# A change to a kernel

A Trainium2 kernel in Tile. Each change is traced through the code before it is run; then its result is given, and at the end why.

## The inputs

From the reference program:

~~~python
D_MODEL = 2048
BATCH = 1
SEQ = 256
DEPTH = 2
DEC_BATCH = 8
DEC_SEQ = 8
PAST_LEN = 1024
PAGE_SIZE = 128
N_META = 16
N_MIXERS = 2
N_HGRN_LAYERS = (DEPTH + 1) // 2
N_SWA_LAYERS = DEPTH // 2
HGRN_EXPAND = 128
HGRN_WIDTH = D_MODEL
HGRN_HEADS = HGRN_WIDTH // HGRN_EXPAND
HGRN_DK = HGRN_EXPAND
HGRN_DV = HGRN_WIDTH // HGRN_HEADS
HGRN_CHUNK = 64
SWA_HEAD_DIM = 64
SWA_Q_HEADS = D_MODEL // SWA_HEAD_DIM
SWA_KV_HEADS = SWA_Q_HEADS // 8
SWA_GROUP = SWA_Q_HEADS // SWA_KV_HEADS
SWA_WIDTH = SWA_Q_HEADS * SWA_HEAD_DIM
SWA_KV_WIDTH = SWA_KV_HEADS * SWA_HEAD_DIM
SWA_SCALE = SWA_HEAD_DIM ** -0.5
WINDOW = 128
SWA_BLOCK = 128
DEEPNORM_ALPHA = (2.0 * DEPTH) ** 0.25
DEEPNORM_BETA = (8.0 * DEPTH) ** -0.25
LN_EPS = 1e-5
RMS_EPS = 1e-6
kernel_name = 'hybrid_hgrn2_swa_sink_deepnorm_step'
_drawn_inputs = setup_inputs
def setup_inputs(seed: int = 0) -> dict:
    key = jax.random.key(seed)
    ks = jax.random.split(key, 16)
    nrm = jax.random.normal
    f32 = jnp.float32
    swa_in_width = 2 * SWA_WIDTH + 2 * SWA_KV_WIDTH
    return {
        'x_prompt': nrm(ks[0], (BATCH, SEQ, D_MODEL), f32),
        'x_sample': nrm(ks[1], (DEC_BATCH, DEC_SEQ, D_MODEL), f32),
        'state_hgrn': 0.5 * nrm(ks[2], (N_HGRN_LAYERS, DEC_BATCH, HGRN_HEADS, HGRN_DK, HGRN_DV), f32),
        'cache_swa_k': nrm(ks[3], (N_SWA_LAYERS, DEC_BATCH, WINDOW, SWA_KV_HEADS, SWA_HEAD_DIM), f32),
        'cache_swa_v': nrm(ks[4], (N_SWA_LAYERS, DEC_BATCH, WINDOW, SWA_KV_HEADS, SWA_HEAD_DIM), f32),
        'meta_tokens': nrm(ks[5], (N_META, D_MODEL), f32),
        'hgrn_w_in': nrm(ks[6], (N_HGRN_LAYERS, D_MODEL, 4 * HGRN_WIDTH), f32) * D_MODEL ** -0.5,
        'hgrn_lb_logits': 0.1 * nrm(ks[7], (DEPTH + 1, HGRN_WIDTH), f32),
        'hgrn_norm_w': 1.0 + 0.02 * nrm(ks[8], (N_HGRN_LAYERS, HGRN_HEADS, HGRN_DV), f32),
        'hgrn_w_out': nrm(ks[9], (N_HGRN_LAYERS, HGRN_WIDTH, D_MODEL), f32) * (HGRN_WIDTH ** -0.5 * DEEPNORM_BETA),
        'swa_w_in': nrm(ks[10], (N_SWA_LAYERS, D_MODEL, swa_in_width), f32) * D_MODEL ** -0.5,
        'swa_sinks': 0.5 * nrm(ks[11], (N_SWA_LAYERS, SWA_Q_HEADS), f32),
        'swa_w_out': nrm(ks[12], (N_SWA_LAYERS, SWA_WIDTH, D_MODEL), f32) * (SWA_WIDTH ** -0.5 * DEEPNORM_BETA),
        'ln_g': 1.0 + 0.02 * nrm(ks[13], (DEPTH, D_MODEL), f32),
        'ln_b': 0.02 * nrm(ks[14], (DEPTH, D_MODEL), f32),
    }
def setup_inputs(seed=0):
    import zlib
    import numpy as np
    out = dict(_drawn_inputs(seed))
    spreads = {}
    factors = {}
    for name, (base, spread) in spreads.items():
        noise = np.random.default_rng([zlib.crc32(name.encode()), seed]).standard_normal(out[name].shape)
        drawn = base * np.exp(spread * noise) if base else spread * noise
        out[name] = __import__('jax').numpy.asarray(drawn.astype(out[name].dtype))
    for name, factor in factors.items():
        out[name] = (out[name] * factor).astype(out[name].dtype)
    return out
~~~

## The kernel

This version passes the check below. Parts that the changes do not touch are left out, as marked.

~~~python
import math
from contextlib import ExitStack
import numpy as np
import concourse.bass as bass
import concourse.tile as tile
from concourse import mybir
from concourse.masks import make_identity
F32 = mybir.dt.float32
F32R = mybir.dt.float32r
U8 = mybir.dt.uint8
AF = mybir.ActivationFunctionType
ALU = mybir.AluOpType
AX = mybir.AxisListType
PSUM = bass.MemoryType.PSUM
P = 128
D = 2048
KT = D // P
# ... lines 18 to 22 left out
TY = T - TM
# ... lines 24 to 27 left out
KC = 4
NKC = KT // KC
BIG = 1e30
def level_masks():
# ... lines 32 to 66 left out
                            else:
                                ok = s // 8 == c // 8
                    m[p, 480 + blk * 128 + j * 32 + c] = ok
# ... lines 70 to 77 stand in the diff
    dist = (i + 16) - a
    f[:, 8:152] = np.where((dist >= 0) & (dist < 128), 0.0, -BIG)
    b = np.arange(256)[None, :]
# ... lines 81 to 85 left out
    for q in range(2):
        kb, kt = np.divmod(np.arange(64)[None, :], 8)
        f[:, 536 + 64 * q:600 + 64 * q] = np.where((kb == 4 * q + i // 32) & (kt <= t), 0.0, -BIG)
    return f
class Stream:
# ... lines 91 to 100 left out
    def add(self, tiles, kouter=False, last_first=True):
# ... lines 102 to 110 left out
    def spawn(self, g):
        self.side.append([self.tick, g])
    def raw(self, n, eng=None):
        e = self.e
        while self.nr < min(n, len(self.cseq)):
            t, kc = self.cseq[self.nr]
            rk = t.get("rk", 2)
            if kc % rk == 0:
                r = t.get("pool", e.wraw).tile([P, rk * KC, P], F32, tag="raw", name=f"raw_{t['name']}_{kc}")
                src = t["w"][kc * KC * P:(kc + rk) * KC * P, t["col"]:t["col"] + P].rearrange("(k p) c -> p k c", p=P)
# ... lines 121 to 124 left out
    def conv_hi(self, n):
        e = self.e
        while self.nh < min(n, len(self.cseq)):
            t, kc = self.cseq[self.nh]
            self.raw(self.nh + 1)
            hi = e.wcv.tile([P, KC, P], F32R, tag="whi", name=f"whi_{t['name']}_{kc}")
# ... lines 131 to 133 left out
    def conv(self, n):
        e = self.e
        while self.nc < min(n, len(self.cseq)):
            t, kc = self.cseq[self.nc]
            self.conv_hi(self.nc + 1)
            lo = e.wcv.tile([P, KC, P], F32R, tag="wlo", name=f"wlo_{t['name']}_{kc}")
            hi = t.pop(("hi", kc))
            e.nc.vector.tensor_tensor(lo, t.pop(("raw", kc)), hi.bitcast(F32), op=ALU.subtract)
# ... lines 142 to 157 left out
    def run(self):
        e = self.e
        nc = e.nc
        while self.i < len(self.seq):
# ... lines 162 to 166 left out
            if "ps" not in t:
                bank, tag = t.get("bank", (e.pj, "pj"))
# ... lines 169 to 174 left out
            hi, lo = t.pop(("hl", kc))
            for kk in range(KC):
# ... lines 177 to 180 left out
                first, last = t["done"] == 1, t["done"] == KT
# ... lines 182 to 192 left out
def hybrid_trunk(tc, x_prompt, x_sample, state_hgrn, cache_k, cache_v, meta, w_in0, lb_logits, norm_w, w_out0,
# ... lines 194 to 200 left out
    with es:
        es.enter_context(tc.manual_schedule())
        pool = lambda name, bufs=1, **kw: es.enter_context(tc.tile_pool(name=name, bufs=bufs, **kw))
        cp = pool("const")
# ... lines 205 to 213 stand in the diff
            return mm.tile([P, 512], F32, tag="mm", name=name)
        xh = [xp.tile([P, TX], F32R, tag=f"xh{k}", name=f"xh{k}") for k in range(KT)]
# ... lines 216 to 222 stand in the diff
        nc.vector.memset(mhalf, -0.5)
        st = Stream(e)
        def split(hi, lo, src):
            nc.scalar.copy(hi, src)
            nc.vector.tensor_tensor(lo, src, hi.bitcast(F32), op=ALU.subtract)
# ... lines 228 to 234 left out
        hp1 = hes.enter_context(tc.tile_pool(name="hg1", bufs=1))
        hp = hes.enter_context(tc.tile_pool(name="hg2", bufs=2))
# ... lines 237 to 239 left out
        def tile_of(name, col, w, hi, lo, epi, t0=0, n=T):
            return {"name": name, "col": col, "w": w, "xh": hi, "xl": lo, "epi": epi, "t0": t0, "n": n}
        xc = {}
        def load_x(c0, n):
            t = xin.tile([P, 3, n * P], F32, tag=f"xin{c0}", name=f"xin{c0}")
            cs = slice(c0 * P, (c0 + n) * P)
# ... lines 246 to 250 left out
        def trans_x(k):
            t = xc[k]
            ps = pm(f"xT{k}")
            nc.tensor.transpose(ps[:, 80:208], t[:, 0, :], ident)
            nc.tensor.transpose(ps[:, 208:336], t[:, 1, :], ident)
            nc.tensor.transpose(ps[:, 0:80], t[0:80, 2, :], ident[0:80, 0:80])
            nc.scalar.copy(xh[k][:, 0:NP], ps[:, NS:T])
            nc.scalar.copy(xh[k][:, NP:T], ps[:, 0:NS])
            nc.vector.tensor_tensor(xl[k][:, 0:NP], ps[:, NS:T], xh[k][:, 0:NP].bitcast(F32), op=ALU.subtract)
            nc.vector.tensor_tensor(xl[k][:, NP:T], ps[:, 0:NS], xh[k][:, NP:T].bitcast(F32), op=ALU.subtract)
# ... lines 261 to 267 stand in the diff
            nc.tensor.matmul(pw[:, 0:128], ones, ones, start=True, stop=True)
        ready = {}
        hd = {}
        one = {}
        for nm, w in (("f", 384), ("qp", 448), ("iT", 384), ("at", 3 * 132), ("a32", 96), ("sq0", 256),
                      ("sq1", 256), ("qi0", 177), ("qi1", 177), ("w64", 64)):
            one[nm] = hp1.tile([P, w], F32, tag=nm, name=nm)
            nc.gpsimd.memset(one[nm], 1.0 if nm == "w64" else 0.0)
        kx, qx = [], []
        for q in range(1, 4):
# ... lines 278 to 299 stand in the diff
        e3 = ct("e3", [P, 48])
        mx = ct("mx", [P, H])
        nw = tv[:, 48:64]
        lng = [tv[:, 64:80], tv[:, 80:96]]
        lnb = [tv[:, 96:112], tv[:, 112:128]]
        def prologue():
            trans_x(3)
            yield 8
            for k in range(KC, KT):
                trans_x(k)
                yield 2 if k < 2 * KC - 1 else 4
                if k == 5:
# ... lines 312 to 316 left out
                    nc.gpsimd.dma_start(mkf[:, 0:864], masks)
                    nc.gpsimd.dma_start(cst, consts)
                if k == 12:
                    ps = pm("tv_ps")
                    nc.tensor.transpose(ps[:, :P], vecs, ident)
                    nc.vector.tensor_copy(tv, ps[:, :P])
                    nc.vector.tensor_tensor(mx, tv[:, 0:16], tv[:, 16:32], op=ALU.max)
                    nc.vector.tensor_tensor(mx, mx, tv[:, 32:48], op=ALU.max)
# ... lines 325 to 333 stand in the diff
                    nc.vector.tensor_tensor(mx, e3[:, 0:16], e3[:, 16:32], op=ALU.add)
                    nc.vector.tensor_tensor(mx, mx, e3[:, 32:48], op=ALU.add)
                    nc.vector.reciprocal(mx, mx)
                    nc.vector.tensor_tensor(lb, e3[:, 0:16], mx, op=ALU.mult)
                    nc.vector.tensor_scalar(oml, lb, -1.0, 1.0, op0=ALU.mult, op1=ALU.add)
            e.DC = 7
            while st.nc < 12:
                yield 0
            nc.vector.tensor_copy(mk, mkf[:, 0:864])
            xes.close()
            open_oh()
        def padded(dst, src, func):
            func(dst[:, 0:288], src[:, 0:288])
            func(dst[:, 288:384].rearrange("p (j w) -> p j w", w=32)[:, :, 0:16],
                 src[:, 288:336].rearrange("p (j w) -> p j w", w=16))
# ... lines 349 to 352 left out
        def epi_f(h):
            def epi(ps):
# ... lines 355 to 357 left out
                kr = hp.tile([P, 384], F32, tag="kr", name=f"kr{h}")
                d["kr"] = kr
                def chain():
                    yield 2
                    nc.vector.tensor_scalar(f, f, oml[:, h:h + 1], lb[:, h:h + 1], op0=ALU.mult, op1=ALU.add)
                    nc.vector.tensor_scalar(kr, f, -1.0, 1.0, op0=ALU.mult, op1=ALU.add)
                st.spawn(chain())
            return epi
        def epi_q(h):
            def epi(ps):
                d = head_state(h)
                padded(d["qp"], ps, lambda o, i: nc.scalar.copy(o, i))
                st.spawn(head_chain(h))
            return epi
        def epi_i(h):
# ... lines 373 to 388 stand in the diff
                d = head_state(h)
                sg = hp.tile([P, T], F32, tag="sg", name=f"sg{h}")
# ... lines 391 to 395 left out
                def chain():
                    yield 2
                    nc.vector.tensor_tensor(sg, sg, ps, op=ALU.mult)
                    ready["g", h] = True
                st.spawn(chain())
# ... lines 401 to 424 left out
        tails = {}
# ... lines 426 to 428 left out
        def head_chain(h):
            d = head_state(h)
            kr, qp, a32, sq, qi = d["kr"], d["qp"], d["a32"], d["sq"], d["qi"]
            at = d["at"].rearrange("p (b w) -> p b w", b=3)
            kk = [kr] + kx
            qq = [qp] + qx
            def level(pl, o, li, wide=True):
                k, q = kk[min(li, 3)], qq[min(li, 3)]
                for blk in range(3):
                    for j in range(4 if blk < 2 or wide else 1):
                        c = blk * 128 + j * 32
                        nc.tensor.matmul(pl[32 * j:32 * j + 32, o + blk * 32:o + blk * 32 + 32], k[:, c:c + 32],
                                         q[:, c:c + 32], start=True, stop=True, tile_position=(0, 32 * j),
                                         skip_group_check=True)
# ... lines 443 to 456 left out
            k8, q8 = kk[3], qq[3]
            fs = hp.tile([P, 8], F32, tag="fs", name=f"fs{h}")
            t8 = tot[8]
            nc.gpsimd.tensor_copy(fs[:, 0:2], t8[:, 34:36])
            nc.gpsimd.tensor_copy(fs[:, 2:8].rearrange("p (j s) -> p j s", s=2),
                                  t8[:, 36:48].rearrange("p (j s) -> p j s", s=4)[:, :, 0:2])
            w64 = d["w64"]
            nc.gpsimd.tensor_copy(w64.rearrange("p (b t) -> p b t", t=8)[:, :, 7], fs)
# ... lines 465 to 467 left out
            for s in range(2):
                nc.gpsimd.tensor_tensor(sq[:, 64:256].rearrange("p (j w) -> p j w", w=64)[:, :, 40 * s:40 * s + 8],
# ... lines 470 to 479 stand in the diff
            adv(h - 1)
            adv(h - 2)
            yield 1
            update(k8, q8, 8, t8, 272)
# ... lines 484 to 486 left out
            for li in range(4):
                pick(pa, 96 * li, li)
            adv(h - 1)
            yield 2
            t16 = tot[16][:, 16:17]
            update(k8, q8, 16, tot[16], 256, kk[1], qq[1])
            tot[32] = total(h, 16, tot[16], 256)
            nc.vector.tensor_scalar(qq[1][:, 271:272], q8[:, 271:272], t16, None, op0=ALU.mult)
# ... lines 495 to 499 left out
            t128 = hp.tile([P, 2], F32, tag="t128", name=f"t128_{h}")
            nc.vector.tensor_tensor(t128[:, 0:1], t64[:, 2:3], t64[:, 3:4], op=ALU.mult)
# ... lines 502 to 504 left out
            nc.vector.tensor_tensor(halves(kr, 0, 64, 256), halves(k64, 0, 64, 256),
                                    t64.rearrange("p (b two) -> p b two", two=2)[:, :, 1:2].to_broadcast([P, 2, 64]),
                                    op=ALU.mult)
# ... lines 508 to 514 stand in the diff
            pb = lv.tile([P, 512], F32, tag="lv", name=f"lv{h}_b")
            d["pb"] = pb
            level(pb, 0, 4, wide=False)
            for blk in range(2):
                for a in range(2):
                    c = blk * 128 + 64 * a
                    nc.tensor.matmul(pb[64 * a:64 * a + 32, 96 + blk * 32:128 + blk * 32], kk[1][:, c:c + 32],
                                     qq[1][:, c + 31:c + 63], start=True, stop=True, tile_position=(0, 64 * a),
                                     skip_group_check=True)
                for a in range(2):
                    c = blk * 128
                    nc.tensor.matmul(pb[32 * a:32 * a + 32, 160 + 64 * blk:224 + 64 * blk],
                                     kk[2][:, c + 32 * a:c + 32 * a + 32], qq[2][:, c + 63:c + 127], start=True,
                                     stop=True, tile_position=(0, 32 * a), skip_group_check=True)
# ... lines 529 to 542 stand in the diff
                nc.scalar.copy(at[64 * a:64 * a + 32, 0:2, 64 * a + 32:64 * a + 64],
                               pb[64 * a:64 * a + 32, 96:160].rearrange("p (b w) -> p b w", b=2))
            nc.scalar.copy(at[0:64, 0:2, 64:128], pb[0:64, 160:288].rearrange("p (b w) -> p b w", b=2))
            for blk in range(3):
                o = 1 if blk < 2 else 0
                nc.vector.copy_predicated(
                    at[:, blk, o:o + 128].rearrange("p (j w) -> p j w", w=32),
                    mk[:, 480 + blk * 128:608 + blk * 128].rearrange("p (j w) -> p j w", w=32),
                    a32[:, blk * 32:blk * 32 + 32].unsqueeze(1).to_broadcast([P, 4, 32]))
            V = hp1.tile([P, 3, P], F32, tag="V", name=f"V{h}")
# ... lines 553 to 571 stand in the diff
                yield 2
                adv(h - 1)
                return
# ... lines 575 to 585 left out
            adv(h)
            yield 3
            adv(h)
# ... lines 589 to 619 stand in the diff
            for s in range(2):
                for j in range(4):
                    b = 2 * j + s
                    nc.tensor.matmul(po[32 * j:32 * j + 32, 256:384], sq[:, 32 * b:32 * b + 32], s0[:, b, :],
                                     start=s == 0, stop=False, tile_position=(0, 32 * j), skip_group_check=True)
            for j, c in ((0, 145), (1, 128)):
                nc.tensor.matmul(po[32 * j:32 * j + 32, 256:384], qi[:, c:c + 32], S[:, 1, :], start=False,
                                 stop=False, tile_position=(0, 32 * j), skip_group_check=True)
            for j in (2, 3, 0, 1):
                nc.tensor.matmul(po[32 * j:32 * j + 32, 256:384], at[:, 2, 32 * j:32 * j + 32], V[:, 2, :],
                                 start=False, stop=True, tile_position=(0, 32 * j), skip_group_check=True)
            nc.tensor.matmul(po[:, 128:256], at[:, 1, 0:128], V[:, 1, :], start=True, stop=False,
                             skip_group_check=True)
            nc.tensor.matmul(po[:, 128:256], qi[:, 0:128], S[:, 0, :], start=False, stop=True, skip_group_check=True)
            nc.tensor.matmul(po[:, 0:128], at[:, 0, 0:128], V[:, 0, :], start=True, stop=True, skip_group_check=True)
# ... lines 635 to 646 left out
            pt = hd[h + 1]["pb"] if h < H - 1 else pm(f"pt{h}")
            for j in range(3):
                nc.tensor.transpose(pt[:, j * P:(j + 1) * P], osc[:, j, :], ident)
            yield
            og = hp1.tile([P, T], F32, tag="og", name=f"og{h}")
# ... lines 652 to 659 left out
            split(oh[h], ol[h], og)
        tiles = {}
        for h in range(H):
# ... lines 663 to 668 stand in the diff
            t["pool"] = wst
        st.add(first, kouter=True)
        st.add([tiles[nm, h] for h in range(1, H) for nm in "fqig"])
        st.raw(1, nc.scalar)
# ... lines 673 to 675 left out
        st.raw(4)
        load_x(4, 4)
        st.raw(8)
        load_x(8, 4)
        st.raw(10)
        load_x(12, 4)
        st.conv(1)
# ... lines 683 to 694 left out
        def epi_z(j):
            def epi(ps):
                if "z2" not in zst:
                    st.drain()
                    hes.close()
                    zp = zes.enter_context(tc.tile_pool(name="z", bufs=1))
                    zst["z2"] = zes.enter_context(tc.tile_pool(name="z2", bufs=2))
# ... lines 702 to 705 left out
        def z_chain(j, ps):
# ... lines 707 to 711 left out
            nc.vector.scalar_tensor_tensor(z, xl[j][:, 0:T].bitcast(F32), ALPHA, z, op0=ALU.mult, op1=ALU.add)
# ... lines 713 to 719 left out
            else:
                dl = zst["z2"].tile([P, T], F32, tag="dl", name=f"dl{j}")
                nc.vector.tensor_tensor(dl, z, mean, op=ALU.subtract)
                nc.vector.scalar_tensor_tensor(mean, dl, 1.0 / (j + 1), mean, op0=ALU.mult, op1=ALU.add)
                nc.scalar.activation(dl, dl, AF.Square, scale=math.sqrt(j / (j + 1.0)))
            nc.vector.tensor_tensor(xl[j], zg, xh[j].bitcast(F32), op=ALU.subtract)
            if j > 0:
                yield 1
                (nc.gpsimd if j < KT - 1 else nc.vector).tensor_tensor(m2, m2, dl, op=ALU.add)
            if j == KT - 1:
                yield from ln_stats()
        zt = [tile_of(f"z{j}", j * P, w_out0[0], oh, ol, epi_z(j)) for j in range(KT)]
        st.add(zt[:3], kouter=True)
        st.add(zt[3:])
        def ln_stats():
            mean, m2 = zst["mean"], zst["m2"]
            yield 6
            ps = pm("ln_mean")
# ... lines 738 to 741 left out
            nc.vector.tensor_tensor(dev, mean, nmb, op=ALU.add)
            nc.scalar.activation(dev, dev, AF.Square, scale=4.0)
            nc.vector.tensor_tensor(m2, m2, dev, op=ALU.add)
            yield 4
            pv = pm("ln_var")
            blks = ((0, 128), (128, 128), (256, 80))
            for j, (o, n) in enumerate(blks):
                nc.tensor.matmul(pv[0:n, j:j + 1], m2[:, o:o + n], ones[:, 0:1], start=True, stop=True,
                                 skip_group_check=True)
            rs = ct("ln_rs", [P, 3])
# ... lines 752 to 757 left out
            for j, (o, n) in enumerate(blks):
                dgs.append(zst["z2"].tile([P, P], F32, tag=f"dg{j}", name=f"dg{j}", bufs=1))
# ... lines 760 to 762 left out
            for j, (o, n) in enumerate(blks):
                nc.tensor.matmul(pb[:, o:o + n], ones[0:n, :], dgs[j][0:n, 0:n], start=True, stop=True,
                                 skip_group_check=True)
            yield 1
            nc.scalar.copy(rbc, pb[:, :T])
        def unfold(dst, ps, n0, n, name, eng=None):
# ... lines 769 to 808 left out
        def epi_k(i):
            def epi(ps):
                if i == 0:
                    st.drain()
# ... lines 813 to 817 left out
                def chain():
                    yield from unfold(kT, ps, 0, T, f"k{i}")
                    nc.sync.dma_start(ksw[64:128, :], kT[0:64, :])
                    nc.sync.dma_start(ksw[0:64, :], kT[64:128, :])
                    yield 2
                    pt = pm(f"kt{i}")
                    nc.tensor.transpose(pt[:, 0:128], kT[:, 144:272], ident)
                    nc.tensor.transpose(pt[0:64, 128:256], kT[:, 272:336], ident)
                    def spread(src, u, half):
                        q, r = 2 * i + u, slice(64 * half, 64 * half + 64)
                        split(L["kzh", q][r, :], L["kzl", q][r, :], src[r, 0:NP])
                        nc.gpsimd.tensor_copy(L["knz", q][r, :], src[r, NP:T])
                    spread(kT, 0, 0)
                    spread(kT, 1, 1)
                    yield 1
                    cs = slice(128 * i, 128 * i + 128)
                    nc.scalar.copy(L["km2"][:, cs], pt[:, 0:128])
                    nc.scalar.copy(L["ks"][:, cs], pt[0:64, 128:256])
                    if i == 1:
                        out_cache(kp_out, ks_out, cache_k, L["km2"], L["ks"])
                    yield 8
                    spread(ksw, 0, 1)
                    spread(ksw, 1, 0)
# ... lines 841 to 848 left out
        def epi_v(i):
            def epi(ps):
                vT = L["ap"].tile([P, T], F32, tag="kT", name=f"vT{i}")
                def chain():
                    yield from unfold(vT, ps, 0, T, f"v{i}")
                    pt = pm(f"vt{i}")
                    nc.tensor.transpose(pt[:, 0:128], vT[:, 16:144], ident)
                    nc.tensor.transpose(pt[:, 128:256], vT[:, 144:272], ident)
                    nc.tensor.transpose(pt[0:16, 256:384], vT[:, 0:16], ident)
                    v2 = L["ap"].tile([P, P], F32, tag="v2", name=f"v2_{i}", bufs=1)
                    nc.vector.tensor_copy(v2.rearrange("p (u t) -> p u t", u=2),
                                          vT[:, 272:336].unsqueeze(1).to_broadcast([P, 2, 64]))
                    nc.tensor.transpose(pt[:, 384:512], v2, ident)
                    yield 1
                    cs = slice(128 * i, 128 * i + 128)
                    nc.scalar.copy(L["vm1"][:, cs], pt[:, 0:128])
                    nc.scalar.copy(L["vm2"][:, cs], pt[:, 128:256])
                    nc.scalar.copy(L["vm0"][0:16, cs], pt[0:16, 256:384])
                    for u in range(2):
                        nc.scalar.copy(L["vs"][64 * u:64 * u + 64, u, cs], pt[64 * u:64 * u + 64, 384:512])
                    if i == 1:
                        out_cache(vp_out, vs_out, cache_v, L["vm2"], L["vs"][:, 0])
                    yield 1
# ... lines 872 to 922 left out
        def visit(n, qq=None):
# ... lines 924 to 929 left out
            if n < KT:
                qh, ql = qq
                kh, kl = L["kzh", n // 4], L["kzl", n // 4]
                pa = [lv.tile([P, 512], F32, tag="lv", name=f"s{c}{n}") for c in "ab"]
                for o, w, t0, k0 in ((0, 144, 0, 0), (144, 256, 128, 16)):
                    for i, (a, b) in enumerate(((ql, kh), (qh, kl), (qh, kh))):
                        for h in range(2):
                            r = halves2[h]
                            nc.tensor.matmul(pa[h][:, o:o + w], a[r, t0:t0 + 128], b[r, k0:k0 + w], start=i == 0,
                                             stop=i == 2, tile_position=(64 * h, 0), skip_group_check=True)
            j = n - 1
            if 0 <= j < KT:
                sm = L["p", j]
                p1, p2 = pm(f"p1_{j}"), pm(f"p2_{j}")
                for h in range(2):
                    nc.tensor.transpose(p1[:, 256 * h:256 * h + 128], sm[:, h, 16:144], ident)
                    nc.tensor.transpose(p1[:, 256 * h + 128:256 * h + 256], sm[:, h, 144:272], ident)
                for h in range(2):
                    nc.tensor.transpose(p2[:, 128 * h:128 * h + 128], sm[:, h, 272:400], ident)
                    nc.tensor.transpose(p2[0:16, 256 + 128 * h:384 + 128 * h], sm[:, h, 0:16], ident)
            px = None
# ... lines 951 to 957 stand in the diff
                            nc.tensor.transpose(px[:, 128 * i:128 * i + 128], cd[:, i].rearrange("p h d -> p (h d)"),
                                                ident)
                    else:
                        for i in range(3):
                            nc.tensor.transpose(px[:, 128 * i:128 * i + 128],
                                                L["sp", q, u][:, 128 * i:128 * i + 128], ident)
            po = None
            j2 = n - 2
            if j2 >= 0:
                po = pm(f"ao{j2}")
            if 0 <= j2 < KT:
                vs = slice(64 * (j2 // 4), 64 * (j2 // 4) + 64)
                t1, t2 = L["t1", j2], L["t2", j2 % 2]
                for v, t, c0, o, w in (("vm1", t1, 0, 0, 256), ("vm2", t2, 0, 128, 128), ("vm0", t2, 256, 0, 128)):
                    for h in range(2):
                        nc.tensor.matmul(po[halves2[h], o:o + w], L[v][:, vs], t[:, c0 + w * h:c0 + w * h + w],
                                         start=v == "vm1", stop=v != "vm1", tile_position=(0, 64 * h),
                                         skip_group_check=True)
# ... lines 976 to 1038 left out
        def sample_scores(q, u):
            ap = L["ap"]
            knz, qs = L["knz", q], L["qs", q]
            ps = [lv.tile([P, 512], F32, tag="lv", name=f"ss{c}{q}_{u}") for c in "ab"]
            for own in range(2):
                for i in range(4):
                    for h in range(2):
                        r = halves2[h]
                        o, w = ((0, 64)[h], 128) if not own else ((128, 0)[h], 64)
                        nc.tensor.matmul(ps[h][32 * i:32 * i + 32, o:o + w], qs[r, 4 * u + i],
                                         knz[r, :] if own else L["kzs", u][r, i], start=True, stop=True,
                                         tile_position=(64 * h, 32 * i), skip_group_check=True)
# ... lines 1051 to 1063 left out
        def epi_gg(j):
            def epi(ps):
                g = L["gp"].tile([P, TY], F32, tag="g", name=f"g1_{j}")
                def chain():
                    yield from unfold(g, ps, TM, TY, f"g{j}", eng=nc.gpsimd)
                    while L["att"]:
                        yield 0
                    if "oh1" not in L:
                        aes.close()
                        op1 = les.enter_context(tc.tile_pool(name="ohl1", bufs=1))
                        L["gs"] = res.enter_context(tc.tile_pool(name="gs", bufs=2, side="right"))
                        L["oh1"] = [op1.tile([P, TY], F32R, tag=f"ph{k}", name=f"ph{k}") for k in range(KT)]
                        L["ol1"] = [op1.tile([P, TY], F32R, tag=f"pl{k}", name=f"pl{k}") for k in range(KT)]
                    sg = L["gs"].tile([P, TY], F32, tag="gsig", name=f"gsig{j}")
                    nc.scalar.activation(sg, g, AF.Sigmoid)
                    nc.vector.tensor_tensor(g, g, L["oT"][:, j, :], op=ALU.mult)
                    yield 2
                    nc.vector.tensor_tensor(g, g, sg, op=ALU.mult)
                    split(L["oh1"][j], L["ol1"][j], g)
                    for nm, k in (("xh", "oh1"), ("xl", "ol1")):
                        gated[nm] = L[k]
                    L["ngate"] += 1
# ... lines 1086 to 1090 left out
        Y = {}
# ... lines 1092 to 1109 left out
        def open_y():
            res.close()
            yp = yes.enter_context(tc.tile_pool(name="y", bufs=1))
            Y["p2"] = yes.enter_context(tc.tile_pool(name="y2", bufs=3))
# ... lines 1114 to 1122 left out
        def epi_y(j):
            def epi(ps):
                while "z" not in Y:
                    st.step()
                def chain():
                    yield 1 + 4 * j if j < 3 else 1
                    z = Y["p2"].tile([P, 3 * P], F32, tag="z1", name=f"z1_{j}")
                    r = Y["r", j]
                    nc.vector.scalar_tensor_tensor(z[:, 0:256], r[:, 0:256], ALPHA, ps[:, 0:256], op0=ALU.mult,
                                                   op1=ALU.add)
                    nc.vector.scalar_tensor_tensor(z[:, 256:384].rearrange("p (u t) -> p u t", u=2),
                                                   r[:, 256:320].unsqueeze(1).to_broadcast([P, 2, 64]), ALPHA,
                                                   ps[:, 256:320].unsqueeze(1).to_broadcast([P, 2, 64]),
                                                   op0=ALU.mult, op1=ALU.add)
                    Y["n"] += 1
                    yield 2
                    pt = pm(f"yt{j}")
                    for b in range(3):
                        nc.tensor.transpose(pt[:, 128 * b:128 * b + 128], z[:, 128 * b:128 * b + 128], ident)
                    yield 1
                    for b in range(3):
                        o = Y["bn"][:, b, j, :] if j < KT - 1 else Y["ag"][:, b, 3:9]
                        nc.vector.bn_stats(o, pt[:, 128 * b:128 * b + 128])
                    if j == KT - 2:
                        ag = Y["ag"]
                        nc.gpsimd.memset(ag[:, :, 0:1], 128.0 * (KT - 1))
                        for b in range(3):
                            nc.vector.bn_aggr(ag[:, b, 1:3], Y["bn"][:, b, 0:KT - 1].rearrange("p c s -> p (c s)"))
                        nc.vector.tensor_scalar(ag[:, :, 2:3], ag[:, :, 2:3], 128.0 * (KT - 1), LN_EPS * D,
                                                op0=ALU.mult, op1=ALU.add)
                    if j == KT - 1:
                        stats()
                    cs = slice(128 * j, 128 * j + 128)
                    nc.vector.tensor_tensor(Y["z"][:, :, cs], pt[:, 0:256].rearrange("p (b f) -> p b f", b=2),
                                            Y["g"][:, cs].unsqueeze(1).to_broadcast([P, 2, P]), op=ALU.mult)
                    h, c = divmod(j, 8)
                    hs = slice(64 * h, 64 * h + 64)
                    nc.vector.tensor_tensor(Y["zs"][hs, 128 * c:128 * c + 128], pt[hs, 256:384], Y["g"][hs, cs],
                                            op=ALU.mult)
                st.spawn(chain())
            return epi
        def gb_parts():
# ... lines 1165 to 1172 left out
            S, M = Y["S"], Y["M"]
# ... lines 1174 to 1182 left out
            for c in range(4):
                cs = slice(512 * c, 512 * c + 512)
                hi = Y["p2"].tile([96, 512], F32R, tag="gbh", name=f"gbh{c}", bufs=1)
# ... lines 1186 to 1190 left out
        def stats():
            M, S = Y["M"], Y["S"]
# ... lines 1193 to 1204 left out
            nc.vector.scalar_tensor_tensor(z0, Y["g"][:, 0:512], nm[:, 0:1], z0, op0=ALU.mult, op1=ALU.add)
            Sv = S.rearrange("p (b c) -> p b c", b=3)[:, :, 0:10].rearrange("p b (u c) -> p b u c", u=2)
            rb = rstd.unsqueeze(2).to_broadcast([P, 3, 2])
# ... lines 1208 to 1210 left out
            nc.vector.tensor_tensor(Sv[:, :, :, 1], nmx, Sv[:, :, :, 0].bitcast(F32), op=ALU.subtract)
            pS = pm("pS")
            nc.tensor.transpose(pS[0:96, 0:128], S.bitcast(F32), ident)
# ... lines 1214 to 1216 left out
            nc.vector.scalar_tensor_tensor(z0, z0, rstd[:, 0:1], Y["b"], op0=ALU.mult, op1=ALU.add)
            nc.sync.dma_start(y_prompt[0, 0:128, 0:512], z0)
        def final_norm():
            rstd, SL = Y["rstd"], Y["SL"]
# ... lines 1221 to 1227 stand in the diff
            R = []
            for i, (b, c) in enumerate(todo):
                R.append(pools[i][0].tile([P, 512], F32, tag=pools[i][1], name=f"R{i}"))
                n = 5 if b < 2 else 10
                nc.tensor.matmul(R[i], SL[32 * b:32 * b + n, :], Y["gb"][32 * b:32 * b + n, 512 * c:512 * c + 512],
                                 start=True, stop=True, tile_position=(32 * b, 0))
            late = []
            for i, (b, c) in enumerate(todo):
                zz = part(b, c)
                if b == 1 and c:
                    r = Y["g"][:, 512 * c:512 * c + 512]
                    nc.scalar.copy(r, R[i])
                    nc.gpsimd.tensor_tensor(zz, zz, r, op=ALU.add)
                    late.append((c, zz))
                    continue
                nc.vector.scalar_tensor_tensor(zz, zz, rstd[:, b:b + 1], R[i], op0=ALU.mult, op1=ALU.add)
# ... lines 1244 to 1256 left out
        st.add(kt[:1], last_first=False)
        st.add(kt[1:] + vt + qt + gt)
        yt = [tile_of(f"y{j}", j * P, w_out1[0], None, None, epi_y(j), 0, TY) for j in range(KT)]
        def before_y(kc):
            while not gated:
                st.step()
            if "n" not in Y:
                Y["n"] = 0
                Y["p1"] = yes.enter_context(tc.tile_pool(name="y1", bufs=4))
                st.spawn(residuals())
                st.spawn(opening())
# ... lines 1268 to 1273 stand in the diff
        st.drain()
        final_norm()
        yes.close()
# ... lines 1277 to 1286 left out
def kernel(**inputs):
# ... lines 1288 to 1293 left out
    for name, a in vals:
        arrays[f"in_{name}_dram"] = a
        args.append(nc.dram_tensor(f"in_{name}_dram", a.shape, mybir.dt.from_np(a.dtype), kind="ExternalInput").ap())
    for i, (shape, dtype) in enumerate(_OUTS):
        dt = mybir.dt.from_np(np.dtype(dtype))
        args.append(nc.dram_tensor(f"out_{i}_dram", shape, dt, kind="ExternalOutput").ap())
# ... lines 1300 to 1303 left out
~~~

## The check

Each version is built for the chip and then run in the instruction-level simulator with its race detector on. The run must end, and the outputs must be finite and agree with the reference within bounds. A version can fail by a data race, a semaphore race, a deadlock, NaN or inf, wrong values, a read of memory that it has not written, or a refusal by the build. The simulator fills memory that was never written with NaN and refuses most reads of bytes that still belong to an earlier tile. Tile gives a tile its slot at its first write; tiles of one tag take their slots in the order in which the code first writes them, while other ready work may be reordered; a deadlock over slots is found when the kernel is built.

## Change 1, to the kernel above

~~~diff
--- before.py
+++ after.py
@@ -70,8 +70,11 @@
     return m
 def constants():
     f = np.zeros((P, 664), np.float32)
-    for row in range(16, 112):
-        f[row, (row - 16) % 32 // 8] = 1.0
+    for row in range(P):
+        g, r = divmod(row, 32)
+        c = r // 8 - 1 if g == 0 else r // 8 + 1
+        if c < 3:
+            f[row, max(c, 0)] = 1.0
     f[[2, 4, 34, 36, 66, 68, 71, 73], 4] = -1.0
     i = np.arange(P)[:, None]
     a = np.arange(144)[None, :]
@@ -205,9 +208,9 @@
         xp = pool("xhl")
         e.wraw = pool("wraw", 4)
         e.wcv = pool("wcv", 10)
-        e.pj = pool("pj", 3, space=PSUM)
+        e.pj = pool("pj", 2, space=PSUM)
         lv = pool("lv", 2, space=PSUM)
-        mm = pool("mm", 3, space=PSUM)
+        mm = pool("mm", 4, space=PSUM)
         def ct(name, shape, dt=F32):
             return cp.tile(shape, dt, tag=name, name=name)
         def pm(name):
@@ -216,7 +219,6 @@
         xl = [xp.tile([P, TX], F32R, tag=f"xl{k}", name=f"xl{k}") for k in range(KT)]
         ident = ct("ident", [P, P])
         make_identity(nc, ident)
-        identr = ct("identr", [P, P], F32R)
         ones = ct("ones", [P, P])
         nc.vector.memset(ones, 1.0)
         mhalf = ct("mhalf", [P, 4])
@@ -261,7 +263,7 @@
         warm = ct("warm", [P, 1])
         vecs = ct("vecs", [P, P])
         mk = ct("mk", [P, 5 * 96 + 384], U8)
-        mkf = hp1.tile([P, 1024], F32, tag="vm", name="mkf")
+        mkf = hp1.tile([P, 864], F32, tag="mkf", name="mkf")
         cst = ct("cst", [P, 664])
         pw = pm("pw")
         for _ in range(8):
@@ -278,22 +280,6 @@
             for l, nm, w in ((kx, "kx", 384), (qx, "qx", 448)):
                 l.append(hp1.tile([P, w], F32, tag=f"{nm}{q}", name=f"{nm}{q}"))
                 nc.gpsimd.memset(l[-1], 0.0)
-        zero = one["at"]
-        K2 = hp1.tile([P, P], F32, tag="K2", name="K2")
-        nc.gpsimd.memset(K2, 0.0)
-        kS = hp1.tile([P, 2, 112], F32R, tag="kS", name="kS")
-        vS = hp1.tile([P, 2, 112], F32R, tag="vS", name="vS")
-        def hi_parts(dst, src, places):
-            for u, view in ((0, src[:, 272:304].rearrange("p (j c) -> p j c", j=2)),
-                            (1, src[:, 320:384].rearrange("p (j w) -> p j w", w=32)[:, :, 0:16])):
-                for o in places:
-                    nc.scalar.copy(dst[:, u, o:o + 32].rearrange("p (j c) -> p j c", j=2), view)
-        def lo_parts(dst, src, o):
-            for u, view in ((0, src[:, 272:304].rearrange("p (j c) -> p j c", j=2)),
-                            (1, src[:, 320:384].rearrange("p (j w) -> p j w", w=32)[:, :, 0:16])):
-                nc.vector.tensor_tensor(dst[:, u, o:o + 32].rearrange("p (j c) -> p j c", j=2), view,
-                                        dst[:, u, 16:48].bitcast(F32).rearrange("p (j c) -> p j c", j=2),
-                                        op=ALU.subtract)
         tv = ct("tv", [P, P])
         lb = ct("lb", [P, H])
         oml = ct("oml", [P, H])
@@ -325,9 +311,6 @@
                     for j in range(3):
                         nc.vector.tensor_tensor(e3[:, j * 16:j * 16 + 16], tv[:, j * 16:j * 16 + 16], mx,
                                                 op=ALU.subtract)
-                    nc.scalar.copy(identr, ident)
-                    for t in (kS, vS):
-                        nc.scalar.copy(t, zero[:, 0:224].rearrange("p (u c) -> p u c", u=2))
                 if k == 13:
                     nc.scalar.activation(e3, e3, AF.Exp)
                 if k == 14:
@@ -373,16 +356,7 @@
             def epi(ps):
                 d = head_state(h)
                 padded(d["iT"], ps, lambda o, i: nc.scalar.copy(o, i))
-                def chain():
-                    yield 2
-                    while h and ("v", h - 1) not in ready:
-                        yield 0
-                    hi_parts(vS, d["iT"], (16, 48))
-                    yield 2
-                    lo_parts(vS, d["iT"], 80)
-                    yield 2
-                    ready["i", h] = True
-                st.spawn(chain())
+                ready["i", h] = True
             return epi
         def epi_g(h):
             def epi(ps):
@@ -470,10 +444,7 @@
                                         q8[:, 288:384].rearrange("p (j w) -> p j w", w=32)[:, :, 8 * s:8 * s + 8],
                                         w64[:, 16:64].rearrange("p (j w) -> p j w", w=16)[:, :, 8 * s:8 * s + 8],
                                         op=ALU.mult)
-            hi_parts(kS, k8, (16, 80))
-            yield 2
-            lo_parts(kS, k8, 48)
-            yield 2
+            yield 3
             pa = lv.tile([P, 512], F32, tag="lv", name=f"lv{h}_a")
             for li in range(4):
                 level(pa, 96 * li, li)
@@ -508,7 +479,6 @@
             nc.scalar.copy(halves(kr, 0, 64, 256, True), halves(k64, 0, 64, 256, True))
             nc.vector.tensor_scalar(qi[:, 64:128], qq[2][:, 191:255], t64[:, 2:3], None, op0=ALU.mult)
             nc.scalar.copy(qi[:, 0:64], qq[2][:, 127:191])
-            nc.scalar.copy(kS[:, 0, 0:16].bitcast(F32), k8[:, 256:272])
             yield 5
             while ("i", h) not in ready:
                 yield 0
@@ -529,14 +499,11 @@
             adv(h - 1)
             iT = d["iT"]
             pk = pm(f"pk{h}")
-            for j in range(2):
-                nc.tensor.transpose(pk[:, j * P:(j + 1) * P], kr[:, j * P:(j + 1) * P], ident)
-                nc.tensor.transpose(pk[0:112, (j + 2) * P:(j + 3) * P], kS[:, j, :].bitcast(F32), ident)
+            for j in range(3):
+                nc.tensor.transpose(pk[:, j * P:(j + 1) * P], (kr if j < 2 else k8)[:, j * P:(j + 1) * P], ident)
             pv = pm(f"pv{h}")
             for j in range(3):
                 nc.tensor.transpose(pv[:, j * P:(j + 1) * P], iT[:, j * P:(j + 1) * P], ident)
-            for u, dst in ((0, pv[0:112, 384:512]), (1, pa[0:112, 384:512])):
-                nc.tensor.transpose(dst.bitcast(F32R), vS[:, u, :], identr)
             yield 1
             pick(pb, 0, 4, wide=False)
             for a in range(2):
@@ -553,19 +520,16 @@
             K = hp1.tile([P, 2, P], F32, tag="K", name=f"K{h}")
             nc.scalar.copy(V.rearrange("p j v -> p (j v)"), pv[:, 0:384])
             nc.scalar.copy(K.rearrange("p j v -> p (j v)"), pk[:, 0:256])
-            nc.scalar.copy(K2[0:16, :], pk[0:16, 256:384])
-            Vs = hp1.tile([112, 2, P], F32, tag="Vs", name=f"Vs{h}")
-            Ks = hp1.tile([112, 2, P], F32R, tag="Ks", name=f"Ks{h}")
-            nc.scalar.copy(Vs[:, 0, :], pv[0:112, 384:512])
-            nc.scalar.copy(Vs[:, 1, :], pa[0:112, 384:512])
-            nc.scalar.copy(Ks.rearrange("p j v -> p (j v)"), pk[0:112, 256:512])
-            vm = hp1.tile([P, 8, P], F32R, tag="vm", name=f"vm{h}")
-            for u in range(2):
-                nc.gpsimd.tensor_tensor(vm[0:112, 4 * u:4 * u + 4, :],
-                                        Vs[:, u, :].unsqueeze(1).to_broadcast([112, 4, P]),
-                                        cst[0:112, 0:4].unsqueeze(2).to_broadcast([112, 4, P]), op=ALU.mult)
+            Kp = [hp1.tile([P, P], F32R, tag=f"K{c}", name=f"K{c}{h}") for c in "hl"]
+            Vp = [hp1.tile([P, P], F32R, tag=f"V{c}", name=f"V{c}{h}") for c in "hl"]
+            vm = [hp1.tile([P, 3, P], F32R, tag=f"vm{c}", name=f"vm{c}{h}") for c in "hl"]
+            for (hi, lo), src in ((Kp, pk), (Vp, pv)):
+                split(hi, lo, src[:, 256:384])
+            for m, v in zip(vm, Vp):
+                nc.gpsimd.tensor_tensor(m, v.bitcast(F32).unsqueeze(1).to_broadcast([P, 3, P]),
+                                        cst[:, 0:3].unsqueeze(2).to_broadcast([P, 3, P]), op=ALU.mult)
             ready["v", h] = True
-            tails[h] = head_tail(h, at, V, K, Ks, vm, fs, t16, t128)
+            tails[h] = head_tail(h, at, V, K, Kp, vm, fs, t16, t128)
             if h < H - 1:
                 yield 2
                 adv(h - 1)
@@ -589,31 +553,34 @@
             for w in (4, 3, 2, 1):
                 yield w
                 adv(h)
-        def head_tail(h, at, V, K, Ks, vm, fs, t16, t128):
+        def head_tail(h, at, V, K, Kp, vm, fs, t16, t128):
             d = head_state(h)
             s0, sq, qi = d["s0"], d["sq"], d["qi"]
             psp = pm(f"psp{h}")
-            for j, (a, v) in enumerate(((K[:, 0, :], V[:, 0, :]), (K[:, 1, :], V[:, 1, :]), (K2, V[:, 2, :]))):
-                nc.tensor.matmul(psp[:, j * P:(j + 1) * P], a, v, start=True, stop=True, skip_group_check=True)
-            pss = []
-            for u in range(2):
-                pss.append(pm(f"pss{h}_{u}"))
-                nc.tensor.matmul(pss[u], Ks[:, u, :], vm[0:112, 4 * u:4 * u + 4, :].rearrange("p b v -> p (b v)"),
-                                 start=True, stop=True)
+            for j in range(2):
+                nc.tensor.matmul(psp[:, j * P:(j + 1) * P], K[:, j, :], V[:, j, :], start=True, stop=True,
+                                 skip_group_check=True)
+            pss = [pm(f"pss{h}_{j}")[:, 0:384 if j == 0 else 256] for j in range(3)] + [psp[:, 256:512]]
+            for i, (a, b) in enumerate(((1, 0), (0, 1), (0, 0))):
+                for j in range(4):
+                    r = slice(32 * j, 32 * j + 32)
+                    nc.tensor.matmul(pss[j], Kp[a][r, :],
+                                     vm[b][r, 0 if j == 0 else 1:3, :].rearrange("p b v -> p (b v)"), start=i == 0,
+                                     stop=i == 2, tile_position=(32 * j, 0), skip_group_check=True)
             yield
             S = hp1.tile([P, 2, P], F32, tag="S", name=f"S{h}")
             nc.scalar.copy(S[:, 0, :], psp[:, 0:P])
             nc.vector.scalar_tensor_tensor(S[:, 1, :], S[:, 0, :], t128[:, 0:1], psp[:, P:2 * P], op0=ALU.mult,
                                            op1=ALU.add)
             sp = hp1.tile([P, P], F32, tag="sp", name=f"sp{h}")
-            nc.vector.scalar_tensor_tensor(sp, S[:, 1, :], t16, psp[:, 2 * P:3 * P], op0=ALU.mult, op1=ALU.add)
+            nc.vector.scalar_tensor_tensor(sp, S[:, 1, :], t16, pss[0][:, 0:P], op0=ALU.mult, op1=ALU.add)
             nc.sync.dma_start(st_p[0, 0, h], sp)
             ns = hp1.tile([P, 8, P], F32, tag="ns", name=f"ns{h}")
             nc.gpsimd.tensor_tensor(ns, s0, fs.unsqueeze(2).to_broadcast([P, 8, P]), op=ALU.mult)
             yield
-            for u in range(2):
-                nu = ns[:, 4 * u:4 * u + 4, :].rearrange("p b v -> p (b v)")
-                nc.vector.tensor_tensor(nu, nu, pss[u], op=ALU.add)
+            for j in range(4):
+                nu = ns[:, 2 * j:2 * j + 2, :].rearrange("p b v -> p (b v)")
+                nc.vector.tensor_tensor(nu, nu, pss[j][:, 128 if j == 0 else 0:], op=ALU.add)
             nc.sync.dma_start(st_s[0, :, h].rearrange("b k v -> k b v"), ns)
             yield
             po = pm(f"po{h}")
@@ -663,6 +630,7 @@
             for nm, off, epi in (("f", 1, epi_f), ("q", 0, epi_q), ("i", 2, epi_i), ("g", 3, epi_g)):
                 tiles[nm, h] = tile_of(f"{nm}{h}", off * D + h * P, w_in0[0], xh, xl, epi(h))
         first = [tiles[nm, 0] for nm in "fqig"]
+        first[2]["bank"] = lv, "lv"
         first[3]["bank"] = lv, "lv"
         for t in first:
             t["rk"] = 1
@@ -951,7 +919,7 @@
             for kind in ("keys", "trans"):
                 if kind in todo:
                     q, u = todo[kind]
-                    px = e.pj.tile([P, 512], F32, tag="pj", name=f"{'ck' if kind == 'keys' else 'st'}{q}_{u}")
+                    px = pm(f"{'ck' if kind == 'keys' else 'st'}{q}_{u}")
                     if kind == "keys":
                         cd = L["cd", u]
                         for i in range(4):
@@ -1221,7 +1189,7 @@
             ys = y_sample.rearrange("b s d -> (b s) d")
             todo = [(0, 1), (1, 1), (2, 0), (0, 2), (1, 2), (2, 1), (0, 3), (1, 3), (1, 0)]
             pools = [(e.pj, "pj"), (e.pj, "pj"), (lv, "lv"), (lv, "lv"), (mm, "mm"), (mm, "mm"), (mm, "mm"),
-                     (e.pj, "pj"), (e.pj, "pj")]
+                     (mm, "mm"), (e.pj, "pj")]
             part = lambda b, c: Y["z"][:, b, 512 * c:512 * c + 512] if b < 2 else Y["zs"][:, 512 * c:512 * c + 512]
             for c in range(1, 4):
                 nc.scalar.activation(part(1, c), part(1, c), AF.Copy, scale=rstd[:, 1:2])
@@ -1268,6 +1236,7 @@
             for t in yt:
                 t["xh"], t["xl"] = gated["xh"], gated["xl"]
         yt[0]["before"] = before_y
+        yt[2]["bank"] = mm, "mm"
         st.add(yt[:3], kouter=True)
         st.add(yt[3:])
         st.run()
~~~

### Trace

1. The diff in order.
- `constants`: columns 0:3 of `cst` become a mask over all 128 rows.
- PSUM pools: `pj` 3 to 2 buffers, `mm` 3 to 4, `lv` unchanged at 2.
- `identr` goes.
- `mkf` gets its own tag and 864 columns.
- `K2`, `kS`, `vS`, `hi_parts`, `lo_parts` and their zero fills go.
- `epi_i` sets `ready["i", h]` at once.
- `head_chain`: two `yield 2` become `yield 3`; the `kS` copy goes; `pk` transposes `k8` block 2; the `vS` transposes go.
- New tags `Kh`, `Kl`, `Vh`, `Vl`, `vmh`, `vml`; `head_tail` uses three `pss` banks plus half of `psp`.
- `first[2]["bank"] = lv, "lv"`.
- `px` moves from `pj` to `mm`.
- `final_norm`: entry 7 of `pools` moves from `pj` to `mm`.
- `yt[2]["bank"] = mm, "mm"`.

2. Mask. Row 0: g=0, r=0, c=-1, column 0. Row 15: c=0, column 0. Row 16: c=1; row 31: c=2. Row 32: c=0+1=1; row 47: r=15, c=2; row 48: c=3, nothing set. Row 127: c=4, nothing. `padded` puts columns 256:272 (prompt tail), 272:288 (two samples), then 16 sample columns at each 32-wide slot from 288. So column 0 is the prompt tail, columns 1 and 2 are the two samples of each 32-row group, and padding rows are zero. Column 4 keeps its -1 entries. The mask matches the layout.

3. Does `k8[:, 256:384]` still hold the right bytes when transposed? The removed copy took its sample columns before `update(k8, q8, 8, t8, 272)`, and its prompt tail later. The limit 272 suggests that sample columns 272 up are left alone; the body of `update` is left out. Could the next head overwrite this shared `kx` tile earlier? `level(pb, 0, 4, wide=False)` reads `kk[3]`, which is `k8`, and no yield stands between it and the `pk` transposes, so the new read is at the same moment as an existing one. Padding columns of K meet zero rows of `vm`, and they come from finite values or memset zeros.

4. `iT`: `ready["i", h]` follows the copies in the same epilogue, and `pv` reads `iT` after the wait on that flag. The removed wait on `("v", h - 1)` guarded `vS`, which no longer exists. Tile orders the scalar writes against the PE reads.

5. New tiles. `split` writes `Kp` and `Vp` in full, [128,128] each; `vm` is written in full, 3 x 128 columns, by GpSimd from SBUF only, which respects its lack of a PSUM port. Single-buffer reuse: `Kp` and `vm` are read in the first segment of `head_tail(h)`, run by the several `adv(h - 1)` calls of the next chain ahead of its own `Kp` writes. Bytes in `hp1`: removed 4096+512+896+896+1024+1024 = 8448; added mkf 3456 + 2048 + 3072 = 8576. That is +128, while `identr` returns 512. Space is no concern.

6. `head_tail` banks. `psp` and three `pss` fill the four `mm` slots. The four row tiles j=0..3 write `pss[0]`, `pss[1]`, `pss[2]` and `psp[256:512]`, all different banks, so the Trainium skill's PSUM page warning about different row tiles in one bank is met. Each start in a bank opens one group only; `psp` columns 0:256 were finished single matmuls, and clearing the bits leaves their data. Widths 384 and 256 agree with `vm`. The add for j=0 takes columns 128:384, which is 256 wide like `nu`.

7. PSUM total: 2+2+4 = 8 banks of 2 KiB, exactly the memory.

8. Who opens `pj` tiles at the same time? `run` takes `bank, tag = t.get("bank", (e.pj, "pj"))` at a tile's first chunk. The flag `kouter=True` interleaves tiles over K chunks: with NKC = 4 the sequence is chunk 0 of each tile, then chunk 1 of each, and so on. The body of `add` is left out, but bank use supports this reading: four `first` tiles formerly took three `pj` plus one `lv`.
- `first`: f0 and q0 in `pj`, i0 and g0 in `lv`. Two and two: fits. `lv0_a` next wants the slot of i0; its chain is spawned in `epi_q(0)` and has at least `yield 3` before `pa`, while i0 and g0 are the next tiles to finish. This closes as far as the printed yields show.
- `yt[:3]`: y0 and y1 in `pj`, y2 now in `mm`. Fits.
- `zt[:3]`: `zt = [tile_of(f"z{j}", j * P, w_out0[0], oh, ol, epi_z(j)) for j in range(KT)]`, followed directly by `st.add(zt[:3], kouter=True)`. `tile_of` returns a dictionary with no "bank" key, and the diff has no hunk here.

9. Run the z start by hand with `pj` at 2. Step 1: z0 chunk 0, four k-tiles, slot 0, group open. Step 2: z1 chunk 0, slot 1, open. Step 3: z2 chunk 0 makes its first write and needs a `pj` slot. Slot 0 is free only after z0's last accessor, which is its epilogue reader behind `t["done"] == KT`, 16 k-tiles; z0 has done 4. Its remaining 12 come in chunks 1 to 3, later on TensorE.

10. Can the scheduler pass z2 and finish z0 first? The kernel enters `tc.manual_schedule()`, and the Trainium skill's TensorE page states that matmuls start and complete in program order. Tiles of one tag are also first written in code order. z2's first matmul waits for z0's release, and z0's release needs matmuls issued behind z2's. Nothing else returns a `pj` slot: the prior i15 and g15 tiles of the first layer have to release their own, and that only supplies slots 0 and 1. With three slots the old code gave z2 the third. The cycle is closed.

11. Remaining places. `px` in `mm`: `visit` already takes p1, p2 and po from `mm`, so four are live in a visit, matching four slots. `final_norm`: nine R tiles over pj 2, lv 2, mm 4, then one reused `pj`; R8 waits for R0's reader on VectorE or ScalarE, which needs no later matmul. Plain `st.add` tiles run one after the other, so two slots suffice.

12. Weighing: the arithmetic rework (mask, split products, banks) closes. The z group needs three simultaneous `pj` accumulators where two exist, on every schedule. A slot deadlock is found when the kernel is built, ahead of any numerical comparison. The residual doubt is the unprinted body of `add`. The forecast is a deadlock at the start of the first output projection.

Verdict before the run: it deadlocks (chance of passing: 5 in 100).

### Result

The version deadlocked.

~~~text
DeadlockException: Deadlock detected!
Tile pj_z2_8609 (needed by I-8610, InstMatmult from kernel.py::185) is waiting for a slot of tag 'pj' of pool 'pj' (bufs=2); all of that tag's slots are held by pj_z0_8454, pj_z1_8549.
Tile raw_z4_0_8642 (needed by I-8643, InstDMACopy from kernel.py::124) is waiting for a slot of tag 'raw' of pool 'wraw' (bufs=4); all of that tag's slots are held by raw_z1_2_8212, raw_z2_2_8236, raw_z3_0_8430, raw_z3_2_8545.
If the tiles on a line above must be live at the same time, raise bufs= for their tag or give some of them another tag.
  line 1269, in kernel: with tile.TileContext(nc) as tc:
~~~

## Trying a fix

Steps 8 to 10 found it: `pj_z2_8609` waits while `pj_z0_8454` and `pj_z1_8549` hold both `pj` slots. The repair must bank z2 elsewhere. `lv` fits; `mm` may not, since `head_tail(15)`, needed for `oh[15]`, takes all four slots.

~~~diff
--- before.py
+++ after.py
@@ -698,4 +698,5 @@
                 yield from ln_stats()
         zt = [tile_of(f"z{j}", j * P, w_out0[0], oh, ol, epi_z(j)) for j in range(KT)]
+        zt[2]["bank"] = lv, "lv"
         st.add(zt[:3], kouter=True)
         st.add(zt[3:])
~~~

With z2 in `lv`, z0 and z1 fit the two `pj` slots, and PSUM stays at eight banks. The risk is the last head: `lv15_a` and `lv15_b` may have to share one slot beside z2. The picks of `pa` precede `pb`, so that should close if z2 starts after `lv15_a`, which is likely but rests on left-out yields. A numerical fault hidden by the deadlock is the other doubt. Chance of passing: 76 in 100.

The patched version passed the check.

The run confirms that z2 in `lv` breaks the cycle and that no numerical fault was hidden behind it; the patched version was not run on a chip. The patch cures the fault for the check and keeps the pool sizes of the change. z2 can leave the last head one `lv` slot; that this still works out rested on left-out yields before the run, and `mm` for z2 was not tested. Banking z2 elsewhere was also not the only possible repair, since the message names more bufs as well, which here would take a bank from `mm` or `lv`.

## Why change 1 failed

The deciding rule comes from the message: a tag needs at least as many bufs as it has tiles that must be live at the same time. Before the change, `pool("pj", 3, space=PSUM)` gave each of the three tiles in `st.add(zt[:3], kouter=True)` its own slot.

On a chip. The build stops while the instructions are being ordered, so no program exists and nothing reaches a chip.

The trace in hindsight. The forecast was right, and steps 8 to 10 decided it. Step 8 read the interleaving without the body of `add`; the message fits that reading. One step claims too much. Step 11: "p1, p2 and po from `mm`, so four are live in a visit, matching four slots" omits the case where both kinds are in `todo`: the loop `for kind in ("keys", "trans")` calls `pm` once per kind, so a visit takes five `mm` tiles if `todo`, whose contents are not printed, holds both. The patched version keeps this, so it did not deadlock there. The readings on space and on the `lv` slots of `first` did not stand in the way of its passing either.

To carry over. When a PSUM pool loses a buffer, count for every `kouter=True` group how many accumulators take that pool's tag, by default or through a `bank` key. Under `tc.manual_schedule()`, as here, a group that opens more unfinished tiles of one tag than the tag has slots deadlocks at build.
